# A change to a kernel

A Trainium2 kernel in Tile. Each change is traced through the code before it is run; then its result is given, and at the end why.

## The inputs

From the reference program:

~~~python
D_MODEL = 1024
BATCH = 1
SEQ = 1024
DEPTH = 2
DEC_BATCH = 8
DEC_SEQ = 1
PAST_LEN = 2048
PAGE_SIZE = 128
HEAD_DIM = 64
DILATED_GROUPS = ((128, 1), (512, 4), (2048, 16))
N_DIL = len(DILATED_GROUPS)
HEADS_PER_GROUP = 4
ATT_QKV = N_DIL * HEADS_PER_GROUP * HEAD_DIM
ATT_OUT = HEADS_PER_GROUP * HEAD_DIM
CONV_DIM = D_MODEL - ATT_OUT
CONV_WIDTH = 31
D_IN = 3 * ATT_QKV + 2 * CONV_DIM
D_FF = 4 * D_MODEL
ROT_DIM = HEAD_DIM // 4
ROPE_THETA = 500000.0
BLK = 128
ATT_SCALE = HEAD_DIM ** -0.5
RMS_EPS = 1e-6
LN_EPS = 1e-5
NEG_INF = -1e30
kernel_name = "hybrid_dilated_attn_conformer_decoder_step"
_drawn_inputs = setup_inputs
def setup_inputs(seed: int = 0) -> dict:
    key = jax.random.key(seed)
    ks = jax.random.split(key, 20)
    f32 = jnp.float32
    def nrm(k, shape, scale):
        return jax.random.normal(k, shape, f32) * scale
    def kv_shape(w):
        return (DEPTH, DEC_BATCH, 2, min(w, PAST_LEN), HEADS_PER_GROUP, HEAD_DIM)
    return {
        "x_prompt": nrm(ks[0], (BATCH, SEQ, D_MODEL), 1.0),
        "x_sample": nrm(ks[1], (DEC_BATCH, DEC_SEQ, D_MODEL), 1.0),
        "cache_kv_w128": nrm(ks[2], kv_shape(DILATED_GROUPS[0][0]), 1.0),
        "cache_kv_w512": nrm(ks[3], kv_shape(DILATED_GROUPS[1][0]), 1.0),
        "cache_kv_w2048": nrm(ks[4], kv_shape(DILATED_GROUPS[2][0]), 1.0),
        "state_conv": nrm(ks[5], (DEPTH, DEC_BATCH, CONV_WIDTH - 1, CONV_DIM), 0.5),
        "w_in": nrm(ks[6], (DEPTH, D_MODEL, D_IN), D_MODEL ** -0.5),
        "w_o": nrm(ks[7], (DEPTH, D_MODEL, D_MODEL), D_MODEL ** -0.5),
        "conv_w": nrm(ks[8], (DEPTH, CONV_WIDTH, CONV_DIM), CONV_WIDTH ** -0.5),
        "conv_b": nrm(ks[9], (DEPTH, CONV_DIM), 0.02),
        "conv_ln_g": 1.0 + nrm(ks[10], (DEPTH, CONV_DIM), 0.02),
        "conv_ln_b": nrm(ks[11], (DEPTH, CONV_DIM), 0.02),
        "norm_mix": 1.0 + nrm(ks[12], (DEPTH, D_MODEL), 0.02),
        "norm_ffn": 1.0 + nrm(ks[13], (DEPTH, D_MODEL), 0.02),
        "w_up": nrm(ks[14], (DEPTH, D_MODEL, D_FF), D_MODEL ** -0.5),
        "w_down": nrm(ks[15], (DEPTH, D_FF, D_MODEL), D_FF ** -0.5),
        "norm_final": 1.0 + nrm(ks[16], (D_MODEL,), 0.02),
    }
def setup_inputs(seed=0):
    import zlib
    import numpy as np
    out = dict(_drawn_inputs(seed))
    spreads = {}
    factors = {'conv_ln_g': 3.756, 'conv_ln_b': 4.519, 'norm_final': 8.102, 'norm_ffn': 4.282}
    for name, (base, spread) in spreads.items():
        noise = np.random.default_rng([zlib.crc32(name.encode()), seed]).standard_normal(out[name].shape)
        drawn = base * np.exp(spread * noise) if base else spread * noise
        out[name] = jnp.asarray(drawn.astype(out[name].dtype))
    for name, factor in factors.items():
        out[name] = (out[name] * factor).astype(out[name].dtype)
    return out
~~~

## The kernel

This version passes the check below. Parts that the changes do not touch are left out, as marked.

~~~python
from contextlib import ExitStack, contextmanager, nullcontext
import concourse.bass as bass
import concourse.tile as tile
from concourse import mybir
from concourse._compat import with_exitstack
F32 = mybir.dt.float32
F32R = mybir.dt.float32r
AF = mybir.ActivationFunctionType
ALU = mybir.AluOpType
AX = mybir.AxisListType
PSUM = bass.MemoryType.PSUM
DRAM = bass.MemoryType.DRAM
P = 128
D = 1024
KD = D // P
SEQ = 1024
NB = 8
TOK = SEQ + NB
# ... lines 19 to 21 left out
CD = 768
NCT = CD // P
# ... lines 24 to 27 left out
BANKS = {'mm': 2, 'sc': 2, 'tr': 2, 'pv': 1, 'ln': 1}
# ... lines 29 to 38 left out
TH = TOK // 2
TQ = TH // 2
# ... lines 41 to 48 left out
SCORES_LATER = 600
# ... lines 50 to 79 left out
):
    nc = tc.nc
    const = ctx.enter_context(tc.tile_pool(name="const", bufs=1))
    wp = ctx.enter_context(tc.tile_pool(name="wp", bufs=1))
    xs = ctx.enter_context(tc.tile_pool(name="xs", bufs=1))
    tp = ctx.enter_context(tc.tile_pool(name="tp", bufs=1))
    dp = ctx.enter_context(tc.tile_pool(name="dp", bufs=1, space=DRAM))
    state = {"piece": 0, "next": 0, "bank": 0, "norm": 1, "lent": []}
    def open_banks(name):
        state["scope"] = ExitStack()
        state["ps"] = state["scope"].enter_context(tc.tile_pool(name=name, bufs=1, space=PSUM, reuse_waits="tile"))
# ... lines 91 to 96 left out
    def bank(tag, name):
        return state["ps"].tile([P, 512], F32, tag=tag, name=name, bufs=BANKS[tag])
# ... lines 99 to 108 left out
    def ps_s(name):
        return state["ps"].tile([P, 2, 256], F32, tag="sc", name=name, bufs=2)
    def ps_t(name):
        return state["ps"].tile([P, 4, P], F32, tag="tr", name=name, bufs=2)
    def ps_o(name):
        return state["ps"].tile([P, 4, P], F32, tag="pv", name=name, bufs=1)
# ... lines 115 to 133 left out
    def later(off):
        tc.cur_priority += off
        yield
        tc.cur_priority -= off
    def next_piece():
        with later(-min(PIECE_SOON, tc.cur_priority)):
            return piece()
    def load_piece(i, pool, tag, bufs):
        n = state["piece"]
        state["piece"] = n + 1
        raw = pool.tile([P, 2, 256], F32, tag=tag, name=f"raw{i}", bufs=bufs)
        ld = state["load"] = nc.sync.dma_start(raw, wst[i])
        if copies:
            with tc.issue_after(ld.ins):
# ... lines 148 to 150 left out
    def split_piece(raw, name):
# ... lines 152 to 154 left out
        state["lo"] = nc.vector.tensor_tensor(lo, raw, hi.bitcast(F32), op=ALU.subtract)
        return hi, lo
    def piece():
        i = state["next"]
        state["next"] = i + 1
# ... lines 160 to 171 left out
    for l in range(DEPTH):
        for b in range(NB):
            for kv in range(2):
                for g, (win, _) in enumerate(GROUPS):
                    n = (win - 1) * 256
                    src = caches[g][l, b, kv].rearrange("t h d -> (t h d)")
                    dst = kvs[g][l, b, kv].rearrange("t h d -> (t h d)")
# ... lines 179 to 181 left out
                    for q in range(parts):
                        o = q * rows * step
                        s_ap = src[256 + o:256 + o + rows * step].rearrange("(r c) -> r c", r=rows)
                        d_ap = dst[o:o + rows * step].rearrange("(r c) -> r c", r=rows)
                        copies.append(lambda s_ap=s_ap, d_ap=d_ap: nc.sync.dma_start(d_ap, s_ap))
    class InOrder:
        def __init__(self):
            self.last = None
        def __call__(self, emit):
            with tc.issue_after(self.last.ins) if self.last else nullcontext():
# ... lines 192 to 195 left out
    def big(name, dt=F32):
        return tp.tile([P, TOK], dt, tag="big", name=name, bufs=3)
    def act(k, name):
        return tp.tile([P, TOK], F32, tag="act", name=name, bufs=NCT) if k < NCT else big(name)
    def spare(name):
        return tp.tile([P, TOK], F32, tag="out", name=name, bufs=2)
    def norm_split(xk, gcol, nm, by_chunks=False):
        xh, xl, acc = [], [], None
        for k in range(KD):
            x = xk(k)
            h = xs.tile([P, TOK], F32R, tag="xh", name=f"xh{nm}_{k}", bufs=8)
            lo = xs.tile([P, TOK], F32R, tag="xl", name=f"xl{nm}_{k}", bufs=8)
            for a, b in ((0, CHUNKS[1][0]), (CHUNKS[1][0], TOK)) if k == 0 and by_chunks else ((0, TOK),):
                nc.scalar.activation(h[:, a:b], x[:, a:b], AF.Copy, scale=gcol(k))
                nc.vector.scalar_tensor_tensor(lo[:, a:b], x[:, a:b], gcol(k), h[:, a:b].bitcast(F32), op0=ALU.mult, op1=ALU.subtract)
            xh.append(h)
            xl.append(lo)
            if acc is None:
                acc = tp.tile([P, TOK], F32, tag="acc", name=f"acc{nm}", bufs=1)
            with later(NORM_LATER):
                if k == 0:
                    nc.scalar.activation(acc, x, AF.Square)
                else:
                    sq = spare(f"sq{nm}_{k}")
# ... lines 220 to 223 left out
    def newton(y, v, t):
        nc.vector.scalar_tensor_tensor(t, y, -0.5, y, op0=ALU.mult, op1=ALU.mult)
        nc.vector.tensor_tensor(t, t, v, op=ALU.mult)
        nc.vector.scalar_tensor_tensor(y, t, 1.5, y, op0=ALU.add, op1=ALU.mult)
    def rstd_from(acc, n, eps, nm, tmp, rounds, bank_of=ps_x, more=()):
# ... lines 229 to 231 left out
        for chunks in rounds:
            p = bank_of(f"rs{nm}{chunks[0][0]}")
            at, m = [], 0
            for lo, w in chunks:
# ... lines 236 to 240 left out
                at.append(m)
# ... lines 242 to 244 left out
            nc.vector.tensor_scalar(v, p[:, :m], 1.0 / n, eps, op0=ALU.mult, op1=ALU.add)
# ... lines 246 to 253 left out
    def quarter_sums(p, sq, first=True, last=True):
        m = TH // 4
        for q in range(4):
            state["sum"] = nc.tensor.matmul(p[32 * q:32 * q + 32, 0:m], ones[:, 0:32], sq[:, m * q:m * q + m], start=first, stop=last,
                                            tile_position=(0, 32 * q), skip_group_check=True)
    def rstd_sums(acc, a, nm, p, more=()):
# ... lines 260 to 263 left out
    def power(p, nm):
        m = TH // 4
        r = big(f"rh{nm}")
        v, y, t = (r[:, 130 * j:130 * j + m] for j in range(3))
        nc.vector.tensor_scalar(v, p[:, :m], 1.0 / D, 1e-6, op0=ALU.mult, op1=ALU.add)
# ... lines 269 to 271 left out
    def rstd_spread(y, acc, a, bank_of):
        m = TH // 4
        for c in range(2):
            b = bank_of(f"rbh{a}{c}")
            for q in range(2):
                state["sum"] = nc.tensor.matmul(b[:, m * q:m * q + m], spread[:, 2 * c + q, :], y, start=True, stop=True)
            nc.scalar.activation(acc[:, a + TQ * c:a + TQ * c + TQ], b[:, :TQ], AF.Copy)
# ... lines 279 to 284 left out
    def layer(l, x_dram, xin, last):
        nm = f"L{l}"
        xh, xl, rstd, norm_rest = xin
        with ExitStack() as pa:
# ... lines 289 to 291 left out
            def columns():
                rd = dp.tile([TOK], F32, tag="rd", name=f"rd{nm}", bufs=1)
# ... lines 294 to 306 left out
            with tc.issue_after(state["load"].ins):
# ... lines 308 to 310 left out
            c_t = [None] * NCT
# ... lines 312 to 317 left out
            snew = ap_.tile([NB, 4, 3], F32, tag="snew", name=f"snew{nm}")
            def utmp(name):
                return ap_.tile([P, CW - 1 + SEQ], F32, tag="u", name=name, bufs=2)[:, 0:TOK]
            def fir(l, j, u, c):
                hw = SEQ // 2
                bx = ap_.tile([P, 2, hw + 16], F32, tag="bx", name=f"bx{nm}_{j}", bufs=1)
                b, xs_ = bx[:, 0], bx[:, 1]
                nc.vector.tensor_tensor(xs_[:, 0:hw + 15], u[:, 0:SEQ + 30:2], u[:, 1:SEQ + 30:2], op=ALU.add)
                nc.gpsimd.memset(b[:, 0:1], 0.0)
# ... lines 327 to 339 stand in the diff
                return bx
            def glu(j, pieces):
                gt = big(f"gt{nm}_{j}")
                u = ap_.tile([P, CW - 1 + SEQ], F32, tag="u", name=f"u{nm}_{j}", bufs=2)
                us = ap_.tile([P, NB, CW], F32, tag="us", name=f"us{nm}_{j}", bufs=1)
                nc.sync.dma_start(us[:, :, 0:CW - 1], stateT[l, j])
                nc.gpsimd.memset(u[:, 0:CW - 1], 0.0)
                for f, chunks in ((1, QUARTERS[2:]), (0, QUARTERS[2:]), (1, QUARTERS[:2]), (0, QUARTERS[:2])) if norm_rest and j == 0 \
                        else ((1, CHUNKS), (0, CHUNKS)):
# ... lines 349 to 351 left out
                    for lo, w in chunks:
                        ps.append(ps_mm(f"glu{nm}_{j}{f}{lo}"))
# ... lines 354 to 357 left out
                    for (lo, w), p in zip(chunks, ps):
                        if f == 1:
                            with later(-min(GATE_SOON, tc.cur_priority)):
                                nc.vector.tensor_tensor(gt[:, lo:lo + w], p[:, :w], rstd[:, lo:lo + w], op=ALU.mult)
                        else:
                            wr = min(w, SEQ - lo)
                            nc.vector.scalar_tensor_tensor(u[:, CW - 1 + lo:CW - 1 + lo + wr], p[:, :wr], 0.5, rstd[:, lo:lo + wr],
                                                           op0=ALU.mult, op1=ALU.mult)
                            if w > wr:
                                nc.vector.scalar_tensor_tensor(us[:, :, CW - 1], p[:, wr:w], 0.5, rstd[:, SEQ:],
                                                               op0=ALU.mult, op1=ALU.mult)
                    if f == 1 and chunks[0][0] == 0:
                        nc.scalar.activation(gt, gt, AF.Tanh, scale=0.5)
                nc.vector.scalar_tensor_tensor(u[:, CW - 1:], gt[:, 0:SEQ], 1.0, u[:, CW - 1:], op0=ALU.add, op1=ALU.mult)
                nc.vector.scalar_tensor_tensor(us[:, :, CW - 1], gt[:, SEQ:], 1.0, us[:, :, CW - 1], op0=ALU.add, op1=ALU.mult)
# ... lines 373 to 376 left out
                with later(CONV_LATER):
                    bx = fir(l, j, u, c)
                    tmp = bx.rearrange("p a b -> p (a b)")[:, 0:NB * CW].rearrange("p (b t) -> p b t", b=NB)
                    nc.vector.tensor_tensor(tmp, us, cwt[:, l, j, :].unsqueeze(1).to_broadcast([P, NB, CW]), op=ALU.mult)
                    nc.vector.tensor_reduce(c[:, SEQ:], tmp, axis=AX.X, op=ALU.add)
                    nc.vector.tensor_scalar(c[:, SEQ:], c[:, SEQ:], prow(l, "cb", j), None, op0=ALU.add)
            def proj(pieces, g, f, name):
                z = big(name)
# ... lines 385 to 406 left out
            def kv_out(g, n, kv, h0, nh, src):
                o = kvp[g][l, kv, :, h0:h0 + nh, :].rearrange("t h d -> t (h d)")
                if g == 0:
                    if n == 7:
                        nc.scalar.dma_start(o, src)
                elif g == 1:
                    if n % 2 == 1:
                        nc.scalar.dma_start(o.rearrange("(i q) d -> q i d", q=4)[n // 2], src)
                else:
                    nc.scalar.dma_start(o.rearrange("(c r) d -> r c d", r=16)[2 * n:2 * n + 2], src)
            def v_unit(g, pieces):
                zz = [proj(pieces, g, f, f"zv{nm}_{g}{f}") for f in range(2)]
                vt[g] = []
                for n0 in range(0, 8, 2):
# ... lines 421 to 424 left out
                    for i in range(2):
# ... lines 426 to 429 left out
                        vt[g].append(v)
# ... lines 431 to 434 left out
            def rotary(z, cos, sin, tmp):
                two = lambda a: a.rearrange("p n m (s e) -> p n m s e", s=2)
                nc.vector.tensor_tensor(two(tmp), two(z)[:, :, :, ::-1], two(sin), op=ALU.mult)
                nc.vector.tensor_tensor(z, z, cos, op=ALU.mult)
                nc.vector.tensor_tensor(z, z, tmp, op=ALU.add)
            def spread_q(p, zq):
                for b0 in range(0, NB, 4):
# ... lines 442 to 444 left out
                    nc.vector.tensor_tensor(dq, ident[:NB, b0:b0 + 4].unsqueeze(2).to_broadcast([NB, 4, P]),
                                            zq.unsqueeze(1).to_broadcast([NB, 4, P]), op=ALU.mult)
                    qb = ps_x(f"qb{nm}_{p}{b0}")
                    nc.tensor.matmul(qb, ones[:NB, :], dq.rearrange("b c d -> b (c d)"), start=True, stop=True)
                    nc.vector.tensor_tensor(kc, kc, qb.rearrange("p (b d) -> p b d", b=4), op=ALU.mult)
# ... lines 450 to 452 left out
            def qk_unit(g, p, pieces):
# ... lines 454 to 468 left out
                nc.vector.tensor_tensor(prod, z[:, 0:P], z[:, P:256], op=ALU.mult)
# ... lines 470 to 473 left out
                for half in range(2):
# ... lines 475 to 496 left out
                    qT.append(q)
                return qT, kT
            def attend(g, p, qT, kT):
                if g not in stat:
                    stat[g] = ap_.tile([P, 8, 8], F32, tag="stat", name=f"stat{nm}_{g}", bufs=2)
                o_t = spare(f"O{nm}_{g}{p}")
                O = o_t[:, 0:SEQ]
                for half in range(2):
                    po = ps_o(f"po{nm}_{g}{p}{half}")
                    for n0 in range(4 * half, 4 * half + 4, 2):
                        tiles = []
                        sh = [ps_s(f"s{nm}_{g}{p}{n0}{h}") for h in range(2)]
                        for i in range(2):
                            n = n0 + i
                            blocks = (n - 1, n) if (g == 0 and n > 0) or (g == 1 and n % 2 == 1) else (n,)
                            tiles.append((n, blocks, P * len(blocks)))
# ... lines 513 to 517 left out
                        for i, (n, blocks, w) in enumerate(tiles):
                            sm = ap_.tile([P, 2, 256], F32, tag="sm", name=f"sm{nm}_{g}{p}{n}", bufs=2)
                            sms.append(sm)
# ... lines 521 to 561 left out
                            nc.gpsimd.dma_start(sd.rearrange("(b i q) s -> q b i s", b=2, q=4)[n // 2, n % 2],
                                                stat[g][:, n, :])
                        else:
                            nc.gpsimd.dma_start(sd.rearrange("(c r) s -> r c s", r=16)[2 * n:2 * n + 2], stat[g][:, n, :])
                    nc.gpsimd.dma_start(mst[:, g - 1], sd.rearrange("(n p) s -> p n s", p=P))
            def sample_scores(g):
                dil = GROUPS[g][1]
                for b in range(0, NB, 2):
                    kc = ap_.tile([P, 2, 256], F32, tag="kvc", name=f"kc{nm}_{g}{b}", bufs=2)
                    qb = ap_.tile([P, 2, 256], F32, tag="kvc", name=f"qb{nm}_{g}{b}", bufs=2)
# ... lines 572 to 578 stand in the diff
            mst = ap_.tile([P, 2, 8, 8], F32, tag="mst", name=f"mst{nm}")
            def sample_softmax():
                pt = ps_t(f"sT{nm}")
                for g in range(3):
                    nc.tensor.transpose(pt[:32, g, :], srow[:, g, :], ident)
                sT = ap_.tile([32, 3, P], F32, tag="sm", name=f"sTs{nm}", bufs=2)
                nc.vector.tensor_copy(sT, pt[:32, 0:3, :])
                pn = ps_t(f"pm{nm}")
                nc.tensor.matmul(pn[:32, 0, 0:12], sel_t, snew.rearrange("p h g -> p (h g)"), start=True, stop=True)
                dg = ap_.tile([32, 3, 4], F32, tag="dg", name=f"dm{nm}")
                nc.vector.tensor_tensor(dg, pn[:32, 0, 0:12].rearrange("p (h g) -> p g h", g=3),
                                        sel[:, NB:].unsqueeze(1).to_broadcast([32, 3, 4]), op=ALU.mult)
# ... lines 591 to 595 left out
                nc.vector.tensor_scalar(sm[:, 2:3], sm[:, 0:1], sm[:, 1:2], -ASCALE, op0=ALU.max, op1=ALU.mult)
# ... lines 597 to 600 left out
                nc.vector.tensor_scalar(sT, sT, sm[:, 6:7], None, op0=ALU.mult)
                nc.vector.tensor_scalar(sn, sn, sm[:, 6:7], None, op0=ALU.mult)
# ... lines 603 to 608 left out
                nc.vector.tensor_tensor(dg, sn.unsqueeze(1).to_broadcast([32, 4, 3]),
                                        sel[:, NB:].unsqueeze(2).to_broadcast([32, 4, 3]), op=ALU.mult)
# ... lines 611 to 615 left out
            def sample_values(pk_s, pn_s):
                vacc = []
                for g in range(3):
                    for i in range(2):
# ... lines 620 to 622 left out
                        else:
                            vc = utmp(f"vc{nm}_{g}{i}")[:, 0:SEQ].rearrange("p (b h d) -> p b h d", b=4, h=4)
                            vacc.append(vc)
# ... lines 626 to 628 left out
                        nc.vector.tensor_tensor(v3, v3, pk_s[:, g, 16 * i:16 * i + 16].unsqueeze(2).to_broadcast([P, 16, HD]),
                                                op=ALU.mult)
# ... lines 631 to 633 left out
                for g in range(3):
                    vn = ap_.tile([NB, 4, HD], F32, tag="kvc", name=f"vnew{nm}_{g}", bufs=2)
                    nc.gpsimd.dma_start(vn.rearrange("p h d -> p (h d)"), vdram[g])
                    nc.vector.tensor_tensor(vn, vn, pn_s[:, :, g:g + 1].to_broadcast([NB, 4, HD]), op=ALU.mult)
# ... lines 638 to 650 left out
            def merge(p):
# ... lines 652 to 659 left out
                for g in range(3):
                    nc.vector.tensor_tensor(ww[:, g], top[g], mx, op=ALU.subtract)
                nc.scalar.activation(ww, ww, AF.Exp, scale=-1.0)
                nc.vector.tensor_tensor(dn, ww[:, 0], den[0], op=ALU.mult)
                for g in (1, 2):
                    nc.vector.tensor_tensor(t, ww[:, g], den[g], op=ALU.mult)
                    nc.vector.tensor_tensor(dn, dn, t, op=ALU.add)
                nc.vector.reciprocal(dn, dn)
                for g in range(3):
                    nc.vector.tensor_tensor(ww[:, g], ww[:, g], dn, op=ALU.mult)
                for g in (0, 2, 1):
# ... lines 671 to 675 left out
                    for half in range(2):
# ... lines 677 to 683 left out
                        nc.vector.tensor_tensor(O[:, cs], O[:, cs], pw.rearrange("p a b -> p (a b)"), op=ALU.mult)
                        if g > 0:
                            nc.vector.tensor_tensor(att[p][:, cs], att[p][:, cs], O[:, cs], op=ALU.add)
            def conv_norm():
                acc = tp.tile([P, TOK], F32, tag="acc", name=f"lnacc{nm}", bufs=1)
                nc.vector.tensor_tensor(acc, c_t[0], c_t[1], op=ALU.add)
                for j in range(2, NCT):
                    nc.vector.tensor_tensor(acc, acc, c_t[j], op=ALU.add)
                for lo, w in CHUNKS:
                    p = ps_x(f"mu{nm}_{lo}")
                    nc.tensor.matmul(p[:, :w], ones, acc[:, lo:lo + w], start=True, stop=True)
                    nc.vector.tensor_scalar(acc[:, lo:lo + w], p[:, :w], 1.0 / CD, None, op0=ALU.mult)
                for j in range(NCT):
                    nc.vector.tensor_tensor(c_t[j], c_t[j], acc, op=ALU.subtract)
                for j in range(NCT):
# ... lines 699 to 705 left out
                for j in range(NCT):
                    nc.vector.tensor_tensor(c_t[j], c_t[j], acc, op=ALU.mult)
                    nc.scalar.activation(c_t[j], c_t[j], AF.Silu, scale=prow(l, "lg", j), bias=prow(l, "lb", j))
            state["lent"] = ["mm", "mm", "sc", "sc", "pv", "tr"]
            ready = {}
            for what, *at in STEPS:
                if what in ("g", "v", "qk"):
                    pieces = [early.pop(0) if early else next_piece() for _ in range(4)]
# ... lines 714 to 717 left out
                elif what == "qk":
                    g, p = at
                    if not stat:
                        state["lent"] = ["mm", "pv", "mm", "mm", "pv", "mm"]
# ... lines 722 to 737 left out
            def cat_split(k, src, halves):
                h = xs.tile([P, TOK], F32R, tag="xh", name=f"ch{nm}_{k}", bufs=8)
                lo = xs.tile([P, TOK], F32R, tag="xl", name=f"cl{nm}_{k}", bufs=8)
                if halves:
                    sv = src[:, 0:SEQ].rearrange("p (e n) -> p e n", e=2)
                    hv, lv = (t[:, 0:SEQ].rearrange("p (n e) -> p e n", e=2) for t in (h, lo))
                    nc.scalar.activation(hv, sv, AF.Copy)
                    nc.scalar.activation(h[:, SEQ:], src[:, SEQ:], AF.Copy)
                    nc.vector.tensor_tensor(lv, sv, hv.bitcast(F32), op=ALU.subtract)
                    nc.vector.tensor_tensor(lo[:, SEQ:], src[:, SEQ:], h[:, SEQ:].bitcast(F32), op=ALU.subtract)
                else:
                    nc.scalar.activation(h, src, AF.Copy)
                    nc.vector.tensor_tensor(lo, src, h.bitcast(F32), op=ALU.subtract)
                ch[k], cl[k] = h, lo
            x = []
            def x_again():
                t = act(len(x), f"x{nm}_{len(x)}")
                nc.scalar.dma_start(t, x_dram(len(x)))
                x.append(t)
            for j in range(NCT):
# ... lines 758 to 780 left out
        state["scope"].close()
        with ExitStack() as pb:
# ... lines 783 to 787 left out
            def parts_of(op, name):
                out = []
                for i in range(2):
                    if op in ("t3", "b11", "t2", "t1", "b12"):
                        hl = [xs.tile([P, TOK], F32R, tag=t, name=f"{op}{t}{name}{i}", bufs=8) for t in ("xh", "xl")]
                    else:
                        hl = [bp.tile([P, TOK], F32R, tag=t, name=f"{op}{t}{name}{i}", bufs=6) for t in ("oh", "ol")]
                    out.append(tuple(t.rearrange("p (k t) -> p k t", k=2) for t in hl))
                return out
            def held(ids):
                h, lo = (bp.tile([P, TOK], F32R, tag=t, name=f"{t}w{ids[0]}", bufs=6) for t in ("oh", "ol"))
                out = []
                for j, i in enumerate(ids):
# ... lines 801 to 803 left out
                    nc.vector.tensor_tensor(lv, raw, hv.bitcast(F32), op=ALU.subtract)
                    out.append((hv, lv))
                return out
            def block(out, f, pieces, parts, first, last):
                for q in range(2):
                    for k, (h, lo_t) in enumerate(parts):
                        wh, wl = (t[:, k % 2, P * f:P * f + P] for t in pieces[k // 2])
                        h, lo_t = (t[:, TQ * q:TQ * q + TQ] for t in (h, lo_t))
                        o = out[:, q, 0:TQ]
                        nc.tensor.matmul(o, wh, h, start=first and k == 0, stop=False, skip_group_check=True)
                        nc.tensor.matmul(o, wh, lo_t, start=False, stop=False, skip_group_check=True)
                        state["mm"] = nc.tensor.matmul(o, wl, h, start=False, stop=last and k == len(parts) - 1, skip_group_check=True)
            i0 = state["next"]
            with later(-min(PIECE_SOON, tc.cur_priority)):
                last_un = [piece_at(i) for i in (i0, i0 + 1, i0 + 2)]
                last_att, first_att = piece_at(i0 + 6), piece_at(i0 + 3)
            with later(-min(GROUP_SOON, tc.cur_priority)):
                w_att = [first_att, *held((i0 + 4, i0 + 5)), last_att]
                w0 = {"a11": held((base, base + 1)), "a21": held((base + 4, base + 5))}
            acc = tp.tile([P, TOK], F32, tag="acc", name=f"accf{nm}", bufs=1)
            class Norm:
                def __init__(self, a):
                    self.a, self.sq, self.n = a, [], 0
                def take(self, k):
# ... lines 828 to 834 left out
                    sq = spare(f"sqf{nm}{k}{self.a}")[:, 0:TH]
                    nc.scalar.activation(sq, xk, AF.Square)
                    if self.n > KD - 2 and not self.a:
                        self.sq.append(sq)
# ... lines 839 to 843 left out
                def spread(self):
                    b, m = pair("pa" if self.a else "pb", f"rbf{nm}{self.a}"), TH // 4
                    for q in range(4):
                        state["sum"] = nc.tensor.matmul(b[:, q // 2, m * (q % 2):m * (q % 2) + m], spread[:, q, :], self.y, start=True,
                                                        stop=True, skip_group_check=True)
                    nc.scalar.activation(acc[:, self.a:self.a + TH].rearrange("p (q n) -> p q n", q=2), b[:, :, 0:TQ], AF.Copy)
                def scale(self, ks):
                    for k in ks:
                        xk = x[k][:, self.a:self.a + TH]
                        mm = nc.vector.scalar_tensor_tensor(xk, xk, prow(l, "ffn", k), acc[:, self.a:self.a + TH], op0=ALU.mult, op1=ALU.mult)
# ... lines 854 to 857 left out
            def add_to(k, a, p):
                xo = x[k][:, a:a + TH].rearrange("p (q n) -> p q n", q=2)
                with later(-min(LAST_SOON, tc.cur_priority)):
                    return nc.vector.tensor_tensor(xo, xo, p[:, :, 0:TQ], op=ALU.add)
# ... lines 862 to 886 left out
            def splits(op, src):
                o = ops[op] = parts_of(op, f"U{nm}")
                def split(i):
                    h, lo_t = (t[:, i % 2, :] for t in o[i // 2])
                    nc.scalar.activation(h, src(i), AF.Copy)
                    return nc.vector.tensor_tensor(lo_t, src(i), h.bitcast(F32), op=ALU.subtract)
                return [lambda i=i: split(i) for i in range(4)]
            def split_tokens(op, src):
                for split in splits(op, src):
                    split()
            b11, b12 = (lambda i: x[i][:, 0:TH]), (lambda i: x[i][:, TH:])
            b21, b22 = (lambda i: x[4 + i][:, 0:TH]), (lambda i: x[4 + i][:, TH:])
# ... lines 899 to 901 left out
            projection(1, (norms[0].sums, norms[0].spread),
                       (*scales[4:], *splits("b21", b21), *scales[:4], *splits("b11", b11)))
            with later(-min(GROUP_SOON, tc.cur_priority)):
                w0 |= {"a12": [piece_at(base + 2), piece_at(base + 3)], "a22": [piece_at(base + 6), piece_at(base + 7)]}
            c0 = {}
            def first_chunk(t, beside={}):
                names = ("f11", "f21") if t == 0 else ("f12", "f22")
                out = {}
                o = ("b21", "b11") if t == 0 else ("b22", "b12")
                steps = [(names[i % 2], blk, o[i // 2], f) for i, blk in enumerate(("a12", "a22", "a11", "a21")) for f in range(2)]
                if t == 0:
                    steps = [steps[i] for i in (0, 1, 2, 4, 5, 3, 6, 7)]
                for n, blk, op, f in steps:
                    first = (n, f) not in out
                    if first:
                        out[n, f] = pair("pa" if n[1:2] == "1" else "pb", f"{n}u{nm}{f}")
                    parts = [(h[:, k, :], lo_t[:, k, :]) for h, lo_t in ops[op] for k in range(2)]
                    with tc.issue_after(state["mm"].ins) if t == 0 else nullcontext():
                        block(out[n, f], f, w0[blk], parts, first, not first)
                    if (n, blk, f) in beside:
                        beside[n, blk, f]()
# ... lines 923 to 932 stand in the diff
                with tc.issue_after(state["mm"].ins):
                    emit()
                state["mm"] = state["sum"]
            first_chunk(0, {("f11", "a11", 0): lambda: tied(norms[1].sums), ("f11", "a11", 1): lambda: tied(norms[1].spread)})
            order = InOrder()
# ... lines 938 to 944 stand in the diff
                nc.vector.tensor_tensor(b11(i), b12(i), b11(i), op=ALU.subtract)
            for i in range(2):
                t2 = big(f"t2{nm}_{i}").rearrange("p (k t) -> p k t", k=2)
                for j in range(2):
                    nc.vector.tensor_tensor(t2[:, j, :], b22(2 * i + j), b11(2 * i + j), op=ALU.subtract)
# ... lines 950 to 957 stand in the diff
            split_tokens("t4", b21)
            def group(name, idx, drain, order=PRODUCTS, beside={}, early=False):
                raw, w = {}, {}
                def load(blk):
                    raw[blk] = [load_piece(idx(blk, i), *((wp, "raw", RAW) if blk == "a12" else (bp, "rawb", 7))) for i in range(2)]
# ... lines 963 to 969 stand in the diff
                    elif step == "s4" and order is LAST:
                        todo = []
                    else:
                        return
                    if (step == "s4") == (order is LAST):
                        todo.append(("s4", "a12", "s2", ALU.subtract))
                    for o, a, b, op in todo:
                        for i in range(2):
                            nc.vector.tensor_tensor(raw[o][i], raw[a][i], raw[b][i], op=op)
                banks = {}
                with later(-min(GROUP_SOON, tc.cur_priority)):
                    for blk in ("a12", "a11", "a21", "a22"):
                        load(blk)
                for blk, op in order:
                    with later(-min(SUMS_SOON if early and blk == "s2" else GROUP_SOON, tc.cur_priority)):
                        sums(blk)
                    with later(-min(GROUP_SOON, tc.cur_priority)):
# ... lines 987 to 989 left out
                    tag, first, last = {"a12": ("d", True, True), "a11": ("a", True, False), "s2": ("a", False, False),
# ... lines 991 to 993 left out
                    for q, f in ((0, 0), (0, 1), (1, 0), (1, 1)) if by_quarters else ((0, 0), (1, 0), (0, 1), (1, 1)):
# ... lines 995 to 999 left out
                        with tc.issue_after(beside["last"][-1].ins) if beside.get("last") else nullcontext():
                            for k in range(4):
                                wh, wl = (t[:, k % 2, P * f:P * f + P] for t in w[k // 2])
                                h, lo_t = (t[:, k % 2, TQ * q:TQ * q + TQ] for t in ops[op][k // 2])
                                o = out[:, q, 0:TQ]
# ... lines 1005 to 1009 left out
                        if by_quarters:
                            with later(-LAST_SOON):
                                beside["ending"](lambda: drain(blk, f, q, out[:, q, 0:TQ]))
                            if (blk, q, f) in beside:
                                beside[blk, q, f]()
                        elif q == 1:
                            with later(-LAST_SOON if order is LAST else 0):
                                drain(blk, f, None, out[:, :, 0:TQ])
# ... lines 1018 to 1020 left out
            fd = [dp.tile([7, P, TOK], F32, tag=f"fd{g}", name=f"fd{nm}_{g}", bufs=1) for g in range(NG)]
            at = {op: i for i, (_, op) in enumerate(PRODUCTS)}
            two = lambda t: t.rearrange("p (f q n) -> p f q n", f=2, q=2)
            def fold(g, c):
                t = {n: big(f"{n}f{nm}_{g}") for n in ("t3", "t2", "t4")}
                t["t1"], t["b11"], t["b21"], t["b22"] = c["f12"], c["f11"], c["f21"], c["f22"]
                for o, a, b in (("t3", "b22", "t1"), ("t1", "t1", "b11"), ("t2", "b22", "t1"), ("t4", "b21", "t2")):
                    nc.vector.tensor_tensor(t[o], t[a], t[b], op=ALU.subtract)
# ... lines 1029 to 1031 left out
            for g in range(1, NG):
                c = {}
                def drain(step, f, _, p, g=g, c=c):
                    def room(n):
                        if f == 0:
                            c[n] = tp.tile([P, TOK], F32, tag="act", name=f"{n}{nm}_{g}", bufs=NCT)
                        return two(c[n])[:, f]
                    def square(n):
                        if f == 1:
                            nc.vector.scalar_tensor_tensor(c[n], c[n], 0.0, c[n], op0=ALU.max, op1=ALU.mult)
# ... lines 1042 to 1045 left out
                    if step == "a12":
                        nc.scalar.activation(room("f11"), p, AF.Copy)
                    elif step == "a11":
                        add("f11")
                    elif step == "s2":
                        nc.scalar.activation(room("f12"), p, AF.Copy)
# ... lines 1052 to 1055 left out
                    elif step == "s4":
                        add("f12")
                    else:
                        nc.scalar.activation(room("f21"), p, AF.Relu)
                        if f == 1:
                            nc.scalar.activation(c["f21"], c["f21"], AF.Square)
                group(f"U{nm}_{g}", lambda blk, i, g=g: base + 16 * g + {"a11": 0, "a12": 2, "a21": 4, "a22": 6}[blk] + i, drain, early=g == 1)
                fold(g, c)
            y = []
            for k in range(KD):
                t = act(k, f"y{nm}_{k}")
                nc.scalar.dma_start(t, x_scr[:, k, :])
                y.append(t)
            for c in range(NG // 2):
                ops.clear()
                for _, op in PRODUCTS:
                    o = ops[op] = parts_of(op, f"D{nm}_{c}")
                    for i in range(2):
                        h, lo_t = o[i]
                        nc.gpsimd.dma_start(lo_t.rearrange("p k t -> p (k t)").bitcast(F32), fd[2 * c + i][at[op]])
                        if op not in ("b22", "t4"):
                            nc.scalar.activation(h, lo_t.bitcast(F32), AF.Copy)
                            nc.vector.tensor_tensor(lo_t, lo_t.bitcast(F32), h.bitcast(F32), op=ALU.subtract)
                def last_operands():
                    for op in ("b22", "t4"):
                        for h, lo_t in ops[op]:
                            nc.scalar.activation(h, lo_t.bitcast(F32), AF.Copy)
                            with tc.issue_after(state["lo"].ins):
                                nc.vector.tensor_tensor(lo_t, lo_t.bitcast(F32), h.bitcast(F32), op=ALU.subtract)
                for u in range(2):
                    def drain(step, f, q, p, u=u):
# ... lines 1087 to 1091 left out
                        for m, t in {"a12": ((0, 0),), "a11": ((0, 0),), "s2": ((0, 1),), "s1": ((1, 1),), "s3": ((1, 1),),
# ... lines 1093 to 1095 left out
                    group(f"D{nm}_{c}{u}", lambda blk, i, c=c, u=u: base + 16 * (2 * c + i) + 8 + 4 * u
                          + {"a11": 0, "a12": 1, "a21": 2, "a22": 3}[blk], drain,
                          *((LAST, last.steps(y, pair)) if c == NG // 2 - 1 and u == 1 else
                            (PRODUCTS, {("s1",): last_operands} if u == 0 else {})))
            state["next"] = base + 16 * NG
        if l < DEPTH - 1:
            open_banks(f"ps{l + 1}")
    early = []
    def first(k):
        t = act(k, f"x0_{k}")
        if k == 0:
            nc.sync.dma_start(t[:, 0:CHUNKS[1][0]], xT[:, k, 0:CHUNKS[1][0]])
            early.append(piece())
# ... lines 1109 to 1111 left out
        if 0 < k < 4:
            early.append(piece())
        return t
    class Last:
        def __init__(self, l):
            self.l = l
        def steps(self, y, pair):
            self.y, self.pair = y, pair
            self.ordered = InOrder()
            self.acc = tp.tile([P, TOK], F32, tag="acc", name=f"accl{self.l}", bufs=1)
            self.begun, self.more = set(), {TH: [], 0: [], TQ: []}
            self.xh, self.xl = {}, {}
            self.beside = b = {"last": [], "mm": None}
            b |= {("s2", 1): self.first, ("s3", 1): lambda: self.second(6), ("s4", 1): lambda: self.second(4), ("a22", 0): self.third, ("a22", 1): self.fourth,
# ... lines 1126 to 1135 left out
        def take(self, k, a, n):
            x, cs = self.y[k][:, a:a + n], slice(a, a + n)
            if self.l < DEPTH - 1:
                g = prow(self.l + 1, "mix", k)
                if k not in self.xh:
                    for t, to in (("xh", self.xh), ("xl", self.xl)):
                        to[k] = xs.tile([P, TOK], F32R, tag=t, name=f"{t}m{self.l + 1}_{k}", bufs=8)
                nc.scalar.activation(self.xh[k][:, cs], x, AF.Copy, scale=g)
                nc.vector.scalar_tensor_tensor(self.xl[k][:, cs], x, g, self.xh[k][:, cs].bitcast(F32), op0=ALU.mult, op1=ALU.subtract)
                nc.sync.dma_start(x_scr[:, k, cs], x)
            if a // TQ in self.begun:
                name = f"sql{self.l}{k}{a}"
                sq = (spare(name) if self.l < DEPTH - 1 else xs.tile([P, TOK], F32, tag="xl", name=name, bufs=8))[:, 0:n]
                nc.scalar.activation(sq, x, AF.Square)
                if a == TH and (self.l == DEPTH - 1 or k < 6) or a == 0 and n == TH and k == 7 and self.l == DEPTH - 1:
                    self.more[a].append(sq)
                elif self.l == DEPTH - 1 and n == TQ:
                    self.more[a].append(sq)
                else:
                    nc.vector.tensor_tensor(self.acc[:, cs], self.acc[:, cs], sq, op=ALU.add)
            else:
                nc.scalar.activation(self.acc[:, cs], x, AF.Square)
                self.begun |= set(range(a // TQ, (a + n) // TQ))
        def out(self, k, a, n):
            cs = slice(a, a + n)
            xc = self.y[k][:, cs]
            self.ordered(lambda: nc.vector.scalar_tensor_tensor(xc, xc, prm[:, DEPTH * NC_L + k:DEPTH * NC_L + k + 1],
                                                                self.acc[:, cs], op0=ALU.mult, op1=ALU.mult))
# ... lines 1164 to 1246 left out
    for l in range(DEPTH):
        src = (lambda k: xT[:, k, :]) if l == 0 else (lambda k: x_scr[:, k, :])
# ... lines 1249 to 1253 left out
def _constants(np):
# ... lines 1255 to 1263 left out
    t2 = 16 * (i % 64)[:, None] + 2 * n[None, :] + (i // 64)[:, None]
# ... lines 1265 to 1273 left out
    return masks, rope, np.ascontiguousarray(rope_s), np.eye(P, dtype=np.float32), sel, np.ascontiguousarray(sel[:, 0:NB].T)
# ... lines 1275 to 1308 left out
def _build(arrays):
# ... lines 1310 to 1312 left out
    ins = [nc.dram_tensor(f"in_{i}_dram", a.shape, mybir.dt.from_np(a.dtype), kind="ExternalInput").ap()
# ... lines 1314 to 1335 left out
~~~

## The check

Each version is built for the chip and then run in the instruction-level simulator with its race detector on. The run must end, and the outputs must be finite and agree with the reference within bounds. A version can fail by a data race, a semaphore race, a deadlock, NaN or inf, wrong values, a read of memory that it has not written, or a refusal by the build. The simulator fills memory that was never written with NaN and refuses most reads of bytes that still belong to an earlier tile. Tile gives a tile its slot at its first write; tiles of one tag take their slots in the order in which the code first writes them, while other ready work may be reordered; a deadlock over slots is found when the kernel is built. The race detector takes semaphore waits and drains, with what follows from them, as order. Queue order serves between TensorE's matmuls and transposes, except in the row-tile case below; on another engine it does not order a compute instruction's write after an earlier compute instruction's read, whatever the distance. It also counts as data races, when nothing orders them, two engines on one PSUM bank and 32-partition quadrant, reads included; two matmuls from different row tiles of one tiling mode into one bank and quadrant; and two Pool instructions in which different Q7 cores both read or both write the same 16 partitions, the cores being counted from each operand's start partition. A wait on an engine's compute instruction covers its earlier compute instructions. Most reads of SBUF or PSUM bytes last written under another tensor's name are refused, padding included.

## Change 1, to the kernel above

~~~diff
--- before.py
+++ after.py
@@ -327,13 +327,14 @@
                 runs = ((c[:, 0:hw], 16, lambda m: u[:, 30 - 2 * m:30 - 2 * m + SEQ:2], lambda m: cwt[:, l, j, 30 - 2 * m:31 - 2 * m]),
                         (b[:, 1:hw + 1], 15, lambda m: u[:, 31 - 2 * m:30 - 2 * m + SEQ:2], lambda m: cwt[:, l, j, 29 - 2 * m:30 - 2 * m]),
                         (c[:, hw:SEQ], 16, lambda m: xs_[:, 15 - m:15 - m + hw], lambda m: hsum[:, l, j, m:m + 1]))
+                steps = state["steps"] = []
                 for (dst, taps, src, tap), bs in zip(runs, (prow(l, "cb", j), None, cb2[:, l, j:j + 1])):
                     if bs is None:
                         nc.scalar.activation(dst, src(0), AF.Copy, scale=tap(0))
                     else:
                         nc.scalar.activation(dst, src(0), AF.Identity, scale=tap(0), bias=bs)
                     for m in range(1, taps):
-                        nc.vector.scalar_tensor_tensor(dst, src(m), tap(m), dst, op0=ALU.mult, op1=ALU.add)
+                        steps.append(nc.vector.scalar_tensor_tensor(dst, src(m), tap(m), dst, op0=ALU.mult, op1=ALU.add))
                 nc.vector.tensor_tensor(c[:, hw:SEQ], c[:, hw:SEQ], c[:, 0:hw], op=ALU.subtract)
                 nc.vector.tensor_tensor(c[:, hw:SEQ], c[:, hw:SEQ], b[:, 1:hw + 1], op=ALU.subtract)
                 nc.vector.tensor_tensor(c[:, 0:hw], c[:, 0:hw], b[:, 0:hw], op=ALU.add)
@@ -572,7 +573,7 @@
                     nc.sync.dma_start(kc, caches[g][l, b:b + 2, 0].rearrange("b (i s) h d -> i s b (h d)", s=dil)[:, 0])
                     nc.gpsimd.dma_start(qb.rearrange("p b d -> p (b d)"),
                                         qdram[g][b:b + 2, :].rearrange("b d -> (b d)").unsqueeze(0).to_broadcast([P, 512]))
-                    with later(SCORES_LATER):
+                    with later(SCORES_LATER), tc.issue_after(state["steps"][5 + 6 * b].ins):
                         nc.vector.tensor_tensor(kc, kc, qb, op=ALU.mult)
                         nc.vector.tensor_reduce(srow[:, g, 4 * b:4 * b + 8], kc.rearrange("p b (h d) -> p (b h) d", d=HD),
                                                 axis=AX.X, op=ALU.add)
@@ -923,10 +924,11 @@
                     if not first:
                         if f == 0:
                             c0[n] = (tp.tile([P, TOK], F32, tag="acc", name=f"f21{nm}_0", bufs=1) if n == "f21" else
-                                     spare(f"f11{nm}_0") if n == "f11" else
+                                     spare(f"f11{nm}_0") if n == "f11" else big(f"f12{nm}_0") if n == "f12" else
                                      tp.tile([P, TOK], F32, tag="act", name=f"{n}{nm}_0", bufs=NCT))
                         o = c0[n].rearrange("p (f q n) -> p f q n", f=2, q=2)[:, f]
-                        nc.scalar.activation(o, out[n, f][:, :, 0:TQ], AF.Relu)
+                        with tc.issue_after(t2_read.ins) if n == "f12" else nullcontext():
+                            nc.scalar.activation(o, out[n, f][:, :, 0:TQ], AF.Relu)
                         if f:
                             nc.scalar.activation(c0[n], c0[n], AF.Square)
             def tied(emit):
@@ -938,7 +940,6 @@
             scales = [lambda k=k: norms[1].scale((k,)) for k in range(KD)]
             for emit in (*scales[4:], *splits("b22", b22), *scales[:4], *splits("b12", b12)):
                 order(emit)
-            first_chunk(1)
             o = ops["t2"] = parts_of("t2", f"U{nm}")
             ops["t1"] = None
             for i in range(4):
@@ -950,8 +951,9 @@
                 nc.scalar.activation(o[i][0], t2, AF.Copy)
                 nc.vector.tensor_tensor(o[i][1], t2, o[i][0].bitcast(F32), op=ALU.subtract)
                 for j in range(2):
-                    nc.vector.tensor_tensor(b21(2 * i + j), b21(2 * i + j), t2[:, j, :], op=ALU.subtract)
+                    t2_read = nc.vector.tensor_tensor(b21(2 * i + j), b21(2 * i + j), t2[:, j, :], op=ALU.subtract)
             split_tokens("t1", b11)
+            first_chunk(1)
             for i in range(4):
                 nc.vector.tensor_tensor(b12(i), b22(i), b12(i), op=ALU.subtract)
             split_tokens("t3", b12)
@@ -963,7 +965,7 @@
                 def sums(step):
                     if step == "s2":
                         for n in ("s1", "s2"):
-                            t = tp.tile([P, TOK], F32, tag="act", name=f"{n}{name}", bufs=NCT) if early else spare(f"{n}{name}")
+                            t = tp.tile([P, TOK], F32, tag="act", name=f"{n}{name}", bufs=NCT) if early and n == "s2" else spare(f"{n}{name}")
                             raw[n] = [t[:, 512 * i:512 * i + 512].rearrange("p (a b) -> p a b", a=2) for i in range(2)]
                         todo = [("s1", "a21", "a22", ALU.add), ("s2", "s1", "a11", ALU.subtract), ("s3", "a11", "a21", ALU.subtract)]
                         raw["s3"], raw["s4"] = raw["a21"], raw["s2" if order is LAST else "a12"]
~~~

### Trace

1. The hunks in order.
 - Hunk 1 (`fir`): collects the tap instructions of the latest `fir` in `state["steps"]`. No new access.
 - Hunk 2 (`sample_scores`): puts the multiply and reduce of each `b` under `tc.issue_after(state["steps"][5 + 6 * b].ins)`. It touches `kc`, `qb` (tag `kvc`, 2 slots) and `srow`.
 - Hunk 3 (`first_chunk`): `f12` moves from tag `act` (6) to tag `big` (3). Its Relu drain goes under `issue_after(t2_read.ins)`.
 - Hunks 4 and 5: `first_chunk(1)` moves behind the `t2` loop and `split_tokens("t1", b11)`. `t2_read` names the last subtraction that reads a `t2` tile.
 - Hunk 6 (`sums`): `s1` of the early group moves from `act` to `spare` (tag `out`, 2). `s2` stays in `act`.

2. List length. Taps are 16, 15 and 16, and `range(1, taps)` gives 15 + 14 + 15 = 44 entries, indices 0 to 43. `b` is 0, 2, 4, 6, so the indices are 5, 17, 29 and 41. All lie inside. Steps 5 is a tap of `c[:, 0:hw]`, 17 one of `b`, 29 and 41 taps of `c[:, hw:SEQ]`. All are Vector instructions, and the score instructions are Vector too, so each gets an edge.

3. Does `state["steps"]` exist at the first `sample_scores`? It is set by `fir`, called from `glu`. The order in `STEPS` is left out, so the first call cannot be placed. `glu` treats `norm_rest and j == 0` specially, which fits a convolution unit early in the layer. In layer 1 the key survives from layer 0 in any case.

4. Can the new edge close a cycle? The score multiply of `b` now follows a tap of a `fir` that was traced earlier. That tap needs `u`, `xs_` and `b` (halves of `bx`), `c`, `cwt` and `hsum`. None of them has tag `kvc`, and no tap reads `srow`. So a `kvc` tile kept longer delays only later `kvc` tiles: for `b = 2`, `kc` and `qb` wait for the multiply and reduce of `b = 0`, which wait for step 5.
 The `qb` load is on the Pool queue, as are the memsets of `b[:, 0:1]` and `u[:, 0:CW - 1]` that feed `fir`. Could that load sit ahead of a memset and block it? The memsets are traced earlier and do not depend on the load, and the tap that the load waits on through its slot must itself be scheduled before that slot is free. A load is placed only with its slot, so any memset that this slot depends on is already ahead. No cycle.

5. Does the NoSync edge remove any wait? It only adds order. The `kc` and `qb` reads keep their waits on the DMAs. Closed.

6. `t2_read` in `first_chunk`. The conditional expression evaluates it only for `n == "f12"`. `first_chunk(0)` has names `f11` and `f21`, so it never looks at it. `first_chunk(1)` runs after the loop that assigns it in the enclosing function. The drain is on Scalar and `t2_read` on Vector. `issue_after` gives edges to instructions on the named instruction's engine, so this edge may be absent altogether. Order for the bytes must then come from the slot.

7. The slots of `big`. `act(k, name)` sends `k` 6 and 7 to `big`, so `x[6]` and `x[7]` hold two of the three. The third goes through `t2_0`, `t2_1` and now `f12`. The first write of `f12` waits for the release of `t2_1`, whose accesses are the two subtractions writing it, the Copy, the low-part subtraction and the two `b21` subtractions, the last being `t2_read`. All of them are traced before the moved `first_chunk(1)`. This is why the move matters: with the old place, `f12` would have come before `t2_0` in tag order. Here the order is right, and the cross-engine wait comes with the slot.

8. Does the `t2` work need anything from the moved `first_chunk(1)`? Tag `xh` has 8 slots: `b11` 2, `b12` 2, `t2` 2, `t1` 2 fill them. `t3` is the ninth and tenth, and waits for a release: `b12`, read only by `first_chunk(1)`. That is traced before `split_tokens("t3", b12)`, which still follows the moved call. So `t2` and `t1` get slots without it, and `t3` after it.
 For `oh` (6 slots): one `held` for `w_att`, two for `a11` and `a21`, then `b21` 2, `b22` 2, `t4` 2. `t4` follows the release of `a11` and `a21`, whose last readers are the matmuls of `first_chunk(1)`.

9. Do those matmuls need drains that wait for `t3` or `t4`? For `t = 1` the steps are f12/a12 f 0 and 1, f22/a22 f 0 and 1, f12/a11 f 0 and 1, f22/a21 f 0 and 1. Four outputs are open at once, two on `pa` and two on `pb`, before any drain; the order of steps is unchanged. So all the matmuls finish with no drain of this chunk, `b12` is released, `t3` and `t4` are split, and `x` is freed. `f22` then gets its `act` slot from an `x[0..5]`. No cycle. The operands `ops["b22"]` and `ops["b12"]` are split before `t2` alters `x`, so values are unchanged by the move.

10. `f12` in `fold`. `t["t1"] = c["f12"]`, and `fold` asks for three `big` tiles, `t3`, `t2` and `t4`, while `f12` holds one of three slots. Is that a deadlock? The call for group 0 and the stores are in left-out lines; the printed reader is `fd`. By then `x[6]` and `x[7]` are free: their last readers are the `t4` split and `b12 = b22 - b12`.
 `t3 = b22 - t1` takes one slot. `t1 = t1 - b11` is in place. `t2 = b22 - t1` takes the second. `t4 = b21 - t2` needs a third, held by `f12`. `t4` reads `t2`, so that one stays. `t3` is read by no later subtraction, only by its store; nor is `f12` needed by `t4`. Either store can go out ahead of `t4`, since other ready work may be reordered, and it frees a slot. It waits for a DMA, not for itself. No cycle in the printed lines. For g from 1 on, `f12` comes from `act` through `room`, as before.

11. Coverage of `f12`. The drain writes `(f q n)` for `f` 0 and 1, q 0 and 1, n 258: 4 × 258 = 1032 = TOK. The Square follows at `f = 1`. All bytes are written under this name before `fold` reads them. Scalar reads PSUM legally, and the output is SBUF F32.

12. `s1` in `out`. Two slots: `f11_0` holds one until `fold` of group 0, `s1` of group 1 takes the other. `s2` of group 1 is in `act`. Does group 1 need two `out` slots? Only `s1` is there, so no. Group 2 asks for both `s1` and `s2` from `out`; one slot frees with `s1` of group 1 after its split, the other with `f11_0` after `fold`. `raw[n]` uses columns 0 to 1023 of 1032; same shape as before. In the later groups the expression still yields `spare` for both, since `early` is false. `act` now carries two tiles fewer.

13. Space: no tag grows and no pool is added. Semaphores are all Tile's.

14. Weighing. The riskiest access is the first write of `f12` into the `big` slot of `t2_1`. It is closed by tag order, with `t2_read` traced ahead of `first_chunk(1)`. Next come the three `big` tiles in `fold` beside `f12`, closed by `t3`'s independence from `t4`. The left-out `STEPS` and `fold` tail are the remaining doubt. The forecast is a pass.

Verdict before the run: it passes the check (chance of passing: 85 in 100).

### Result

The version passed the check. It also gave the right result on a Trainium2 chip.

## Why change 1 passed

A near version deadlocked:

~~~text
DeadlockException: Deadlock detected!
Tile raw109_7492 (needed by I-7493, InstDMACopy from kernel.py::145) is waiting for a slot of tag 'rawb' of pool 'B0' (bufs=7); all of that tag's slots are held by raw108_7490, raw92_7026, raw93_7028, raw96_7031, raw97_7033, raw98_7036, raw99_7038.
Tile raw111_7487 (needed by I-7488, InstDMACopy from kernel.py::145) is waiting for a slot of tag 'raw' of pool 'wp' (bufs=3); all of that tag's slots are held by raw110_7485, raw94_7021, raw95_7024.
Tile t2L0_0_6945 (needed by I-6946, InstTensorTensor from kernel.py::950) is waiting for a slot of tag 'big' of pool 'tp' (bufs=3); all of that tag's slots are held by f12L0_0_6857, xL0_6_5445, xL0_7_5447.
[cut]
~~~

From that version to this one:

~~~diff
--- before.py
+++ after.py
@@ -928,5 +928,6 @@
                                      tp.tile([P, TOK], F32, tag="act", name=f"{n}{nm}_0", bufs=NCT))
                         o = c0[n].rearrange("p (f q n) -> p f q n", f=2, q=2)[:, f]
-                        nc.scalar.activation(o, out[n, f][:, :, 0:TQ], AF.Relu)
+                        with tc.issue_after(t2_read.ins) if n == "f12" else nullcontext():
+                            nc.scalar.activation(o, out[n, f][:, :, 0:TQ], AF.Relu)
                         if f:
                             nc.scalar.activation(c0[n], c0[n], AF.Square)
@@ -940,5 +941,4 @@
             for emit in (*scales[4:], *splits("b22", b22), *scales[:4], *splits("b12", b12)):
                 order(emit)
-            first_chunk(1)
             o = ops["t2"] = parts_of("t2", f"U{nm}")
             ops["t1"] = None
@@ -952,6 +952,7 @@
                 nc.vector.tensor_tensor(o[i][1], t2, o[i][0].bitcast(F32), op=ALU.subtract)
                 for j in range(2):
-                    nc.vector.tensor_tensor(b21(2 * i + j), b21(2 * i + j), t2[:, j, :], op=ALU.subtract)
+                    t2_read = nc.vector.tensor_tensor(b21(2 * i + j), b21(2 * i + j), t2[:, j, :], op=ALU.subtract)
             split_tokens("t1", b11)
+            first_chunk(1)
             for i in range(4):
                 nc.vector.tensor_tensor(b12(i), b22(i), b12(i), op=ALU.subtract)
~~~

The weak place is the third slot of `big`. `act(k, name)` sends `k` of 6 and 7 to `big`, so `x[6]` and `x[7]` hold two of `bufs=3`, and `t2_0`, `t2_1` and the moved `f12` share the last.

The rule comes from the check's text: tiles of one tag are first written in code order. With `first_chunk(1)` after the `t2` loop, `f12` is first written once `t2_1` has been read for the last time. Nothing in the `t2` loop needs `f12`.

The near version called `first_chunk(1)` first. Its message shows `t2L0_0_6945` waiting for `big`, all held by `f12L0_0_6857`, `xL0_6_5445` and `xL0_7_5447`. `f12` is kept until `fold` reads it. `x[6]` and `x[7]` are still read by the `t2` loop and later subtractions. `fold` also needs `f22`, whose `act` slot likely waits for an `x` tile that the same subtractions read. The waits for `raw` and `rawb` likely follow from this, as the weights ahead are not consumed; the message is cut.

The decisive line is the moved `first_chunk(1)`. The `issue_after(t2_read.ins)` is likely inert: the edge goes to instructions on the Vector engine, while the drain is on Scalar.

The trace in hindsight. The forecast was right. Step 7 decided it, and its slot count agrees with the holders in the near version's message. Step 6 rightly refused to rest on the new edge. Recounts agree: 44 list entries, indices 5, 17, 29 and 41, eight `xh` tiles before `t3`, and two tiles fewer in `act`. Steps 3 and 10 rested on left-out lines (`STEPS`, the call of `fold` for group 0 and its stores), step 8's "read only by" on the unprinted `PRODUCTS`. Step 4's "placed only with its slot" was a guess about the builder. The pass settles the doubts on `state["steps"]`, the `kvc` edge, the `big` tiles in `fold` and `s1` in `out`, as far as this build goes.

To carry over. When a long-lived tile is moved to a tag shared with short-lived ones, list the tag's first writes in code order and check that the tag's slots are never all held by earlier-written tiles kept until work that needs a later one. Do not count on `issue_after` to order an instruction of another engine.
